# A change to a kernel

A Trainium2 kernel in Tile. Each change is traced through the code before it is run; then its result is given, and at the end why.

## The inputs

From the reference program:

~~~python
D_MODEL = 1024
BATCH = 1
SEQ = 2048
DEPTH = 1
HEAD_DIM = 64
BLOCK = 128
SWA_Q_HEADS = 8
SWA_KV_HEADS = 2
SWA_GROUP = SWA_Q_HEADS // SWA_KV_HEADS
WINDOW = 128
SWA_WIDTH = SWA_Q_HEADS * HEAD_DIM
KV_WIDTH = SWA_KV_HEADS * HEAD_DIM
LRU_WIDTH = D_MODEL // 4
LRU_BLOCKS = 8
LRU_BLOCK_W = LRU_WIDTH // LRU_BLOCKS
CONV_WIDTH = 4
LRU_C = 8.0
FOX_HEADS = 4
FOX_WIDTH = FOX_HEADS * HEAD_DIM
D_MIX = SWA_WIDTH + LRU_WIDTH + FOX_WIDTH
OFF_KA = SWA_WIDTH
OFF_VA = OFF_KA + KV_WIDTH
OFF_XB = OFF_VA + KV_WIDTH
OFF_GB = OFF_XB + LRU_WIDTH
OFF_QC = OFF_GB + LRU_WIDTH
OFF_KC = OFF_QC + FOX_WIDTH
OFF_VC = OFF_KC + FOX_WIDTH
OFF_FC = OFF_VC + FOX_WIDTH
IN_COLS = OFF_FC + FOX_HEADS
IN_SPLITS = (OFF_KA, OFF_VA, OFF_XB, OFF_GB, OFF_QC, OFF_KC, OFF_VC, OFF_FC)
N_GROUPS = 4
EXPERTS_PER_GROUP = 4
N_EXPERTS = N_GROUPS * EXPERTS_PER_GROUP
TOP_K = 2
D_EXPERT = 256
EPS = 1e-6
F32 = jnp.float32
kernel_name = 'hymba_style_hybrid_swa_rglru_fox_hmoe_adaln'
~~~

The reference program's inputs, by name, type and shape:

~~~text
x: float32 [1, 2048, 1024]
c: float32 [1, 1024]
w_mod: float32 [1, 1024, 6144]
b_mod: float32 [1, 6144]
norm_mix: float32 [1, 1024]
norm_ffn: float32 [1, 1024]
w_in: float32 [1, 1024, 2052]
w_out: float32 [1, 1024, 1024]
out_gain: float32 [1, 1024]
sinks: float32 [1, 8]
conv_w: float32 [1, 4, 256]
conv_b: float32 [1, 256]
lru_wa: float32 [1, 8, 32, 32]
lru_ba: float32 [1, 256]
lru_wx: float32 [1, 8, 32, 32]
lru_bx: float32 [1, 256]
lru_lam: float32 [1, 256]
fox_bf: float32 [1, 4]
w_router_group: float32 [1, 1024, 4]
b_router_group: float32 [1, 4]
w_router_expert: float32 [1, 1024, 16]
b_router_expert: float32 [1, 16]
w_gate: float32 [1, 16, 1024, 256]
w_up: float32 [1, 16, 1024, 256]
w_down: float32 [1, 16, 256, 1024]
norm_final: float32 [1024]
~~~

## The kernel

This version passes the check below. Parts that the changes do not touch are left out, as marked.

~~~python
import numpy as np
from contextlib import ExitStack
import concourse.bass as bass
import concourse.bacc as _bacc
import concourse.tile as _tile
from concourse import mybir as _mybir
from concourse._compat import with_exitstack
from concourse.bass_utils import run_bass_kernel_spmd as _run
F32 = _mybir.dt.float32
F32R = _mybir.dt.float32r
BF16 = _mybir.dt.bfloat16
I32 = _mybir.dt.int32
AF = _mybir.ActivationFunctionType
ALU = _mybir.AluOpType
AX = _mybir.AxisListType
PSUM = bass.MemoryType.PSUM
DRAM = bass.MemoryType.DRAM
D = 1024
S = 2048
NT = S // 128
NC = S // 512
KD = D // 128
NV = 6 * 64 + 4
NE = 16
NG = 4
NL = NE + NG
EPS = 1e-6
NEG = -1.0e30
def bview(ap, parts=128):
    return bass.AP(tensor=ap.tensor, offset=ap.offset, ap=[[0, parts]] + [list(a) for a in ap.ap][1:])
@with_exitstack
def tile_kernel(ctx, tc, A, out, dbg=None):
    nc = tc.nc
    dbg = dbg or {}
    pers = ctx.enter_context(tc.tile_pool(name="pers", bufs=1))
    dram = ctx.enter_context(tc.tile_pool(name="dram", bufs=1, space=DRAM))
    ps = ctx.enter_context(tc.tile_pool(name="ps", bufs=2, space=PSUM))
    V, G, ACT, PE, SP = nc.vector, nc.gpsimd, nc.scalar, nc.tensor, nc.sync
    def f32(ap):
        return ap.bitcast(F32)
    def mm(o, l, r, first, last):
        PE.matmul(o, l, r, start=first, stop=last)
    qa_d = dram.tile([2, 512, S], F32, name="qa_d")
    ka_d = dram.tile([2, 128, S], F32, name="ka_d")
    qc_d = dram.tile([2, 256, S], F32, name="qc_d")
    kc_d = dram.tile([2, 256, S], F32, name="kc_d")
    v_d = dram.tile([S, 768], F32, name="v_d")
    cum_d = dram.tile([4, S], F32, name="cum_d")
    y_d = dram.tile([8, 128, S], F32, name="y_d")
    mod_d = dram.tile([4, D], F32, name="mod_d")
    x1_d = dram.tile([S + 128, D], F32, name="x1_d")
    h2_d = dram.tile([S + 128, D], F32, name="h2_d")
    list_d = dram.tile([NL * S, 2], I32, name="list_d")
    jmp = pers.tile([128, 128], F32, name="jmp")
    G.iota(jmp, pattern=[[1, 128]], base=0, channel_multiplier=-1, allow_small_or_imprecise_dtypes=True)
    ident = pers.tile([128, 128], F32, name="ident")
    V.tensor_scalar(ident, jmp, 0.0, None, op0=ALU.is_equal)
    ones = pers.tile([128, 128], F32, name="ones")
    V.memset(ones, 1.0)
    def bank(tag):
        return ps.tile([128, 512], F32, name=tag, tag=tag, bufs={"sc": 3, "tp": 3, "pv": 2}[tag])
    def rsqrt(pool, v, r, n, tag):
        t = pool.tile([128, n], I32, name=tag + "_t", tag=tag + "_t")
        V.tensor_scalar(t, v.bitcast(I32), 1, None, op0=ALU.logical_shift_right)
        V.tensor_scalar(r.bitcast(I32), t, -1.0, 1597463007.0, op0=ALU.mult, op1=ALU.add)
        u = pool.tile([128, n], F32, name=tag + "_u", tag=tag + "_u")
        for _ in range(3):
            V.tensor_tensor(u, r, r, op=ALU.mult)
            V.scalar_tensor_tensor(u, u, -0.5, v, op0=ALU.mult, op1=ALU.mult)
            V.scalar_tensor_tensor(r, u, 1.5, r, op0=ALU.add, op1=ALU.mult)
    def softplus_neg(pool, z, o, n, tag):
        a = pool.tile([128, n], F32, name=tag + "_a", tag=tag + "_a")
        b = pool.tile([128, n], F32, name=tag + "_b", tag=tag + "_b")
        s2 = pool.tile([128, n], F32, name=tag + "_s2", tag=tag + "_s2")
        ACT.activation(a, z, AF.Abs)
        ACT.activation(a, a, AF.Exp, scale=-1.0)
        V.tensor_scalar(b, a, 2.0, None, op0=ALU.add)
        V.reciprocal(b, b)
        V.tensor_tensor(b, a, b, op=ALU.mult)
        V.tensor_tensor(s2, b, b, op=ALU.mult)
        V.tensor_scalar(a, s2, 2.0 / 17, None, op0=ALU.mult)
        for k in range(15, 1, -2):
            V.scalar_tensor_tensor(a, a, 2.0 / k, s2, op0=ALU.add, op1=ALU.mult)
        V.scalar_tensor_tensor(a, a, 2.0, b, op0=ALU.add, op1=ALU.mult)
        V.tensor_scalar(b, z, -1.0, 0.0, op0=ALU.mult, op1=ALU.max)
        V.tensor_tensor(o, a, b, op=ALU.add)
    def split(hi, lo, src, lo_eng=None):
        ACT.activation(hi, src, AF.Copy)
        (lo_eng or V).tensor_tensor(lo, src, f32(hi), op=ALU.subtract)
    H = S // 2
    with ExitStack() as p1:
        hp = p1.enter_context(tc.tile_pool(name="hT", bufs=1, reuse_waits="tile"))
        wk = p1.enter_context(tc.tile_pool(name="wk1", bufs=2, reuse_waits="tile"))
        hhi = [hp.tile([128, KD, 512], F32R, name=f"hhi{c}") for c in range(2)]
        hlo = [hp.tile([128, KD, 512], F32R, name=f"hlo{c}") for c in range(2)]
        AB = hp.tile([128, 16], F32, name="AB")
        halo = hp.tile([128, 2, 3], F32, name="halo")
        hlast = hp.tile([128, 2], F32, name="hlast")
        clast = hp.tile([32, 1], F32, name="clast")
        wg = hp.tile([128, 2, 2, 128], F32, name="wg")
        sp4 = hp.tile([128, 2], F32, name="sp4")
        sp8 = hp.tile([128, 2], F32, name="sp8")
        ca = hp.tile([128, KD], F32, name="ca")
        cT = hp.tile([128, KD], F32, name="cT")
        gm = hp.tile([128, KD], F32, name="gm")
        convp = hp.tile([128, 2, 5], F32, name="convp")
        lrub = hp.tile([128, 2, 3], F32, name="lrub")
        bf = hp.tile([128, 4], F32, name="bf")
# ... lines 109 to 114 left out
        def w_load(i):
            w = wk.tile([128, KD, 128], F32, name="wraw")
            SP.dma_start(w, A["w_inT"][i])
            return w
        def w_split(w):
            hi = wk.tile([128, KD, 128], F32R, name="whi", bufs=4)
            lo = wk.tile([128, KD, 128], F32R, name="wlo", bufs=4)
            split(hi, lo, w)
            return hi, lo
        xq = {}
        def x_load(hf, c):
            xq[hf, c] = []
            for t in range(4):
                x = wk.tile([128, D], F32, name="x", bufs=4)
                r0 = hf * H + c * 512 + t * 128
                SP.dma_start(x, A["x"][r0:r0 + 128, :])
                xq[hf, c].append(x)
        def x_norm(hf, c):
            ssq = wk.tile([128, 4], F32, name="ssq")
            rs = wk.tile([128, 4], F32, name="rs")
            for t, x in enumerate(xq[hf, c]):
                sq = wk.tile([128, D], BF16, name="sq", bufs=1)
                ACT.activation(sq, x, AF.Square, accum_out=ssq[:, t:t + 1])
            V.tensor_scalar(ssq, ssq, 1.0 / D, EPS, op0=ALU.mult, op1=ALU.add)
            rsqrt(wk, ssq, rs, 4, "rq")
            for t, x in enumerate(xq[hf, c]):
                G.tensor_scalar(x, x, rs[:, t:t + 1], 1.0, op0=ALU.mult, op1=ALU.mult)
        def x_k(hf, c, k):
            p = bank("tp")
            for t, x in enumerate(xq[hf, c]):
                PE.transpose(p[:, t * 128:(t + 1) * 128], x[:, k * 128:(k + 1) * 128], ident)
            h = wk.tile([128, 512], F32, name="hraw")
            V.tensor_scalar(h, p, AB[:, 8 + k:9 + k], AB[:, k:k + 1], op0=ALU.mult, op1=ALU.add)
            split(hhi[c][:, k, :], hlo[c][:, k, :], h, G if k % 2 else V)
        ACT.activation(ca, cT, AF.Silu)
        with tc.tile_pool(name="mod", bufs=1, reuse_waits="tile") as mp:
            acc = mp.tile([128, 2 * D], F32, name="acc")
# ... lines 152 to 154 left out
            for k in range(KD):
                w = mp.tile([128, 2 * D], F32, name="wm", bufs=4)
# ... lines 157 to 169 left out
            sp = mp.tile([128, 2], F32, name="sp")
            softplus_neg(mp, lrub[:, :, 2], sp, 2, "spl")
            V.tensor_scalar(sp4, sp, -4.0, None, op0=ALU.mult)
            V.tensor_scalar(sp8, sp, -8.0, None, op0=ALU.mult)
        lp = p1.enter_context(tc.tile_pool(name="lru", bufs=2, reuse_waits="tile"))
        vp = p1.enter_context(tc.tile_pool(name="vf", bufs=1, reuse_waits="tile"))
# ... lines 176 to 179 left out
        def proj(wh, wl, c):
            p = bank("sc")
            for k in range(KD):
                mm(p, wh[:, k, :], hhi[c][:, k, :], k == 0, False)
                mm(p, wh[:, k, :], hlo[c][:, k, :], False, False)
                mm(p, wl[:, k, :], hhi[c][:, k, :], False, k == KD - 1)
            return p
        lt = {}
        def xb_evac(c, h, p):
            b = lp.tile([128, 515], F32, name="xb", bufs=4)
            lt["xb", c, h] = b
            V.tensor_copy(b[:, 0:3], halo[:, h, :])
            ACT.activation(b[:, 3:515], p, AF.Copy)
            V.tensor_copy(halo[:, h, :], b[:, 512:515])
        def gb_evac(c, h, p):
            b = lp.tile([128, 512], F32, name="gb", bufs=4)
            lt["gb", c, h] = b
            ACT.activation(b, p, AF.Gelu_apprx_tanh)
        def lru_a(c, h):
            xb = lt["xb", c, h]
            xc = lp.tile([128, 512], F32, name="xc")
            lt["xc", c, h] = xc
            V.tensor_scalar(xc, xb[:, 0:512], convp[:, h, 0:1], convp[:, h, 4:5], op0=ALU.mult, op1=ALU.add)
            for k in range(1, 4):
                V.scalar_tensor_tensor(xc, xb[:, k:k + 512], convp[:, h, k:k + 1], xc, op0=ALU.mult, op1=ALU.add)
        def lru_b(c, h):
            ra = lp.tile([128, 512], F32, name="ra")
            lt["ra", c, h] = ra
            for g, dst in ((0, ra), (1, lt["xb", c, h][:, 0:512])):
                p = bank("pv")
                mm(p, wg[:, h, g, :], lt["xc", c, h], True, True)
                ACT.activation(dst, p, AF.Sigmoid, bias=lrub[:, h, g:g + 1])
        def lru_c(hf, c):
            tts = [lp.tile([128, 512], F32, name="tt") for h in range(2)]
            for h in range(2):
                ACT.activation(tts[h], lt["ra", c, h], AF.Tanh, scale=sp4[:, h:h + 1])
                ACT.activation(lt["ra", c, h], lt["ra", c, h], AF.Exp, scale=sp8[:, h:h + 1])
            for h in range(2):
                ACT.activation(tts[h], tts[h], AF.Sqrt, scale=-1.0)
            for h in range(2):
                tt, ra, xc, gb = tts[h], lt["ra", c, h], lt["xc", c, h], lt["gb", c, h]
                V.tensor_tensor(xc, xc, lt["xb", c, h][:, 0:512], op=ALU.mult)
                V.scalar_tensor_tensor(tt, ra, 1.0, tt, op0=ALU.add, op1=ALU.mult)
                V.tensor_tensor(xc, xc, tt, op=ALU.mult)
# ... lines 224 to 228 left out
        def mod_sec(sec):
            ac = wk.tile([128, D], F32, name="ac", bufs=1)
            G.memset(ac, 0.0)
            G.dma_start(ac[0:1, :], A["b_mod"][:, sec * D:(sec + 1) * D])
            for k in range(KD):
                w = wk.tile([128, D], F32, name="x", bufs=4)
                SP.dma_start(w, A["w_mod"][k * 128:(k + 1) * 128, sec * D:(sec + 1) * D])
                V.scalar_tensor_tensor(ac, w, ca[:, k:k + 1], ac, op0=ALU.mult, op1=ALU.add)
            return ac
        def mod_out(sec, ac):
            for n in range(2):
                sl = slice(n * 512, (n + 1) * 512)
                p = bank("pv")
                mm(p[0:32, :], ones[:, 0:32], ac[:, sl], True, True)
                r = wk.tile([1, 512], F32, name="hraw")
                ACT.activation(r, p[0:1, :], AF.Copy)
                if sec == 4:
                    g2 = wk.tile([1, 512], F32, name="hraw")
                    G.dma_start(g2, A["norm_ffn"][:, sl])
                    V.scalar_tensor_tensor(r, r, 1.0, g2, op0=ALU.add, op1=ALU.mult)
                G.dma_start(mod_d[sec - 2:sec - 1, sl], r)
        jobs = [(ka_d, 0, 1.0, 8)] + [(qa_d, i, 0.125, 9 + i) for i in range(4)] + \
               [(kc_d, 0, 1.0, 4), (kc_d, 1, 1.0, 5), (qc_d, 0, 0.125, 6), (qc_d, 1, 0.125, 7)]
        NJ = len(jobs)
        wvh = vp.tile([128, KD, NV], F32R, name="wvh")
        wvl = vp.tile([128, KD, NV], F32R, name="wvl")
        def wv_k(k):
            wv = vp.tile([128, NV], F32, name="wv", bufs=2)
            SP.dma_start(wv, A["w_vf"][k * 128:(k + 1) * 128, :])
            split(wvh[:, k, :], wvl[:, k, :], wv)
        for hf in range(2):
            for c in range(2):
                for i in range(4):
                    p = proj(*wt[i], c)
                    if i < 2:
                        xb_evac(c, i, p)
                    else:
                        gb_evac(c, i - 2, p)
                    if c == 0:
# ... lines 268 to 274 left out
                        if i >= 2:
                            lru_a(0, i - 2)
                    else:
                        if i == 0:
                            lru_b(0, 0), lru_b(0, 1)
                        elif i == 2:
                            lru_c(hf, 0)
                            nxt = w_split(w_load(jobs[0][3]))
                        else:
                            raw = w_load(jobs[1][3])
            acs = {}
            for j, (dst, ct, scl, _) in enumerate(jobs):
# ... lines 287 to 291 left out
                for c in range(2):
                    p = proj(wh, wl, c)
                    hi = wk.tile([128, 512], F32R, name="ehi")
                    lo = wk.tile([128, 512], F32R, name="elo")
# ... lines 296 to 298 left out
                    for s, e in ((0, hi), (1, lo)):
                        SP.dma_start(dst[s, ct * 128:(ct + 1) * 128, o:o + 512], f32(e))
                    if j == 0 and c == 0:
                        lru_a(1, 0), lru_a(1, 1)
                    if j == 0 and c == 1:
                        lru_b(1, 0), lru_b(1, 1)
                    if j == 1 and c == 0:
                        lru_c(hf, 1)
                    if hf == 0 and c == 0 and 3 <= j <= 6:
                        mod_out(j - 1, acs[j - 1])
                    if hf == 0 and c == 1 and 2 <= j <= 5:
                        acs[j] = mod_sec(j)
                    if j >= 5:
                        wv_k((j - 5) * 2 + c)
                    if hf == 0 and j == 7 and c == 1:
                        x_load(1, 0)
                    if hf == 0 and j == 8 and c == 0:
                        x_norm(1, 0)
            fz = vp.tile([128, 8, 4], F32, name="fz")
            if hf == 0:
                wt = []
            for t in range(8):
# ... lines 321 to 328 left out
                v = wk.tile([128, 6, 2, 64], F32R, name="v")
# ... lines 330 to 335 left out
                if hf == 0:
                    if t < 4:
                        wt.append(w_split(w_load(t)))
                    if t >= 4 and t < 7:
                        for k in range((t - 4) * 3, min(KD, (t - 3) * 3)):
                            x_k(1, 0, k)
                    if t == 7:
                        x_load(1, 1)
            lf = vp.tile([128, 8, 32], F32, name="lf")
            V.memset(lf, 0.0)
            lz = vp.tile([128, 32], F32, name="lz")
            softplus_neg(vp, fz.rearrange("p t h -> p (t h)"), lz, 32, "spf")
            V.tensor_copy(lf[:, :, 0:4], lz.rearrange("p (t h) -> p t h", h=4))
            zz = vp.tile([32, 4, 128], F32, name="zz")
            V.memset(zz, 1.0)
            V.memset(zz[:, :, 0:1], 0.0)
            for c in range(2):
# ... lines 353 to 355 left out
                ls = wk.tile([32, 512], F32, name="hraw")
                V.tensor_tensor_scan(ls, zz.rearrange("p t k -> p (t k)"), p[0:32, :], 0.0, op0=ALU.mult, op1=ALU.add)
                l3 = ls.rearrange("p (t k) -> p t k", k=128)
                of = vp.tile([32, 5], F32, name="of")
                V.tensor_copy(of[:, 0:1], clast)
                V.tensor_tensor_scan(of[:, 1:5], zz[:, 0, 1:5], l3[:, :, 127], clast, op0=ALU.mult, op1=ALU.add)
                V.tensor_copy(clast, of[:, 4:5])
                cs = wk.tile([32, 4, 128], F32, name="hraw")
                V.tensor_tensor(cs, l3, of[:, 0:4].unsqueeze(2).to_broadcast([32, 4, 128]), op=ALU.add)
                o = hf * H + c * 512
                G.dma_start(cum_d[:, o:o + 512], cs[0:4].rearrange("p t k -> p (t k)"))
    with ExitStack() as p2:
        cn = p2.enter_context(tc.tile_pool(name="swac", bufs=1, reuse_waits="tile"))
        wk = p2.enter_context(tc.tile_pool(name="wk2", bufs=2, reuse_waits="tile"))
        dist = cn.tile([128, 256], F32, name="dist")
        G.iota(dist, pattern=[[-1, 256]], base=128, channel_multiplier=1, allow_small_or_imprecise_dtypes=True)
        msk = cn.tile([128, 256], F32, name="msk")
        msk2 = cn.tile([128, 256], F32, name="msk2")
# ... lines 374 to 376 left out
        bias = cn.tile([128, 8, 256], F32, name="bias")
        for h in range(8):
            V.scalar_tensor_tensor(bias[:, h, :], dist, -(2.0 ** -(h + 1)), msk, op0=ALU.mult, op1=ALU.add)
        sink = cn.tile([128, 8], F32, name="sink")
        G.dma_start(sink, bview(A["sinks"]))
        def swa_load(c):
            kh = wk.tile([128, 2, 512], F32R, name="skh", bufs=3)
            kl = wk.tile([128, 2, 512], F32R, name="skl", bufs=3)
            qt = wk.tile([128, 8, 512], F32R, name="qt")
            va = wk.tile([128, 4, 256], F32R, name="va", bufs=3)
            sl = slice(c * 512, (c + 1) * 512)
            for s, kt in ((0, kh), (1, kl)):
                for r in (0, 64):
                    SP.dma_start(f32(kt[r:r + 64]), ka_d[s][:, sl].rearrange("(v c) t -> c v t", c=64))
                SP.dma_start(f32(qt[s * 64:s * 64 + 64]), qa_d[s][:, sl].rearrange("(h c) t -> c h t", c=64))
            SP.dma_start(f32(va), v_d[sl, 0:256].rearrange("(t p) c -> p t c", p=128))
            return kh, kl, qt, va
        def swa_unit(n, kv, cur, prv, yst):
            qo = (n % 4) * 128
            t = wk.tile([128, 4, 256], F32, name="st", bufs=4)
            mx = wk.tile([128, 4], F32, name="mx", bufs=4)
            rs = wk.tile([128, 4], F32, name="rsum", bufs=4)
            es = wk.tile([128, 4], F32, name="es", bufs=4)
            blk = []
            if n > 0:
                blk.append((0, prv if n % 4 == 0 else cur, ((n - 1) % 4) * 128))
            blk.append((1, cur, qo))
            o = blk[0][0] * 128
            for gp in range(2):
                sc = bank("sc").rearrange("p (g k) -> p g k", g=2)
                for gi in range(2):
                    h = kv * 4 + gp * 2 + gi
                    if n > 0 and n % 4:
                        k0 = ((n - 1) % 4) * 128
                        mm(sc[:, gi, :], cur[2][:, h, qo:qo + 128], cur[0][:, kv, k0:k0 + 256], True, False)
                        mm(sc[:, gi, :], cur[2][:, h, qo:qo + 128], cur[1][:, kv, k0:k0 + 256], False, True)
                    else:
                        for b, src, k0 in blk:
                            for x in range(2):
# ... lines 416 to 422 left out
            V.tensor_tensor(es, sink[:, kv * 4:kv * 4 + 4], mx, op=ALU.subtract)
            V.tensor_scalar(mx, mx, -1.0, None, op0=ALU.mult)
            for g in range(4):
                ACT.activation(t[:, g, o:], t[:, g, o:], AF.Exp, bias=mx[:, g:g + 1], accum_out=rs[:, g:g + 1])
# ... lines 427 to 432 left out
            for b, src, k0 in blk:
# ... lines 434 to 436 left out
                hi = wk.tile([128, 512], F32R, name="pthi", bufs=3)
                lo = wk.tile([128, 512], F32R, name="ptlo", bufs=3)
# ... lines 439 to 443 left out
            tmp = wk.tile([128, 2, 128], F32, name="ytmp")
            for r, q in ((0, 64), (64, 0)):
                b = r // 64
                ACT.activation(tmp[r:r + 64], p4[q:q + 64, :, b, :], AF.Copy)
                V.tensor_tensor(yst[r:r + 64, kv * 2:kv * 2 + 2, qo:qo + 128], p4[r:r + 64, :, b, :], tmp[r:r + 64], op=ALU.add)
        prv = cur = None
        for c in range(NC):
            prv, cur = cur, swa_load(c)
            yst = wk.tile([128, 4, 512], F32, name="yst")
# ... lines 453 to 456 left out
    with ExitStack() as p2:
        hd = p2.enter_context(tc.tile_pool(name="fox", bufs=6, reuse_waits="tile"))
        wk = p2.enter_context(tc.tile_pool(name="wk3", bufs=2, reuse_waits="tile"))
        cmask = wk.tile([128, 128], F32, name="cmask", bufs=1)
        V.tensor_scalar(cmask, jmp, 0.0, NEG, op0=ALU.is_gt, op1=ALU.mult)
        def fox_load(h, c):
            q = hd.tile([128, 512], F32R, name="fq", bufs=2)
            kh = hd.tile([128, 512], F32R, name="fkh")
            kl = hd.tile([128, 512], F32R, name="fkl")
            v = hd.tile([128, 4, 128], F32R, name="fv")
            b = hd.tile([128, 512], F32, name="fb")
# ... lines 468 to 476 left out
        def fox_row(hb, i):
            c, r = i // 4, i % 4
            q = hb[c][0][:, r * 128:(r + 1) * 128]
            row = wk.tile([128, S], F32, name="row", bufs=8)
            bd = wk.tile([128, 128], F32, name="bd")
            mx = wk.tile([128, 2], F32, name="fmx", bufs=4)
# ... lines 483 to 485 left out
            for cc in range(c + 1):
                n = 512 if cc < c else (r + 1) * 128
                sc = bank("sc")
                mm(sc[:, 0:n], q, hb[cc][1][:, 0:n], True, False)
                mm(sc[:, 0:n], q, hb[cc][2][:, 0:n], False, True)
                full = n if cc < c else n - 128
                segs = [(0, full, hb[cc][4][:, 0:full])] if full else []
                if cc == c:
                    segs.append((full, 128, bd))
# ... lines 495 to 500 left out
            ng = mx[:, a:a + 1]
            V.tensor_scalar(ng, prev, -1.0, None, op0=ALU.mult)
            rs = wk.tile([128, 1], F32, name="frs", bufs=4)
            ACT.activation(row[:, 0:n], row[:, 0:n], AF.Exp, bias=ng, accum_out=rs)
# ... lines 505 to 507 left out
        def fox_out(h, c, hb, rows):
            pv = bank("pv")
            nj = 4 * c + 4
            for j in range(nj):
# ... lines 512 to 516 left out
                hi = wk.tile([128, 512], F32R, name="pthi", bufs=3)
                lo = wk.tile([128, 512], F32R, name="ptlo", bufs=3)
                split(hi[:, n0:], lo[:, n0:], p[:, n0:])
                vt = hb[j // 4][3][:, j % 4, :]
                PE.matmul(pv[:, n0:], vt, hi[:, n0:], start=j == 0, stop=False, skip_group_check=True)
                PE.matmul(pv[:, n0:], vt, lo[:, n0:], start=False, stop=j == nj - 1, skip_group_check=True)
            tmp = wk.tile([128, 512], F32, name="ftmp")
            yo = wk.tile([128, 512], F32, name="fyo")
            r = (h % 2) * 64
            q = 64 - r
            ACT.activation(tmp[r:r + 64], pv[q:q + 64], AF.Copy)
            V.tensor_tensor(yo[r:r + 64], pv[r:r + 64], tmp[r:r + 64], op=ALU.add)
            SP.dma_start(y_d[6 + h // 2][r:r + 64, c * 512:(c + 1) * 512], yo[r:r + 64])
        for h in range(4):
            hb = []
            for c in range(NC):
                hb.append(fox_load(h, c))
                rows = [fox_row(hb, 4 * c + r) for r in range(4)]
                fox_out(h, c, hb, rows)
    nreg = []
    with ExitStack() as p3:
        cn = p3.enter_context(tc.tile_pool(name="p3c", bufs=1, reuse_waits="tile"))
        wk = p3.enter_context(tc.tile_pool(name="p3w", bufs=2, reuse_waits="tile"))
        li = cn.tile([128, NL, 16, 2], I32, name="li")
        V.memset(li, 0)
        G.iota(li[:, :, :, 0], pattern=[[0, NL], [0, 16]], base=S, channel_multiplier=1)
        for e in range(NL):
            SP.dma_start(list_d[e * S:(e + 1) * S, :].rearrange("(p j) w -> p (j w)", p=128),
                         li[:, e].rearrange("p j w -> p (j w)"))
        zt = cn.tile([128, D], F32, name="zt")
        V.memset(zt, 0.0)
        SP.dma_start(h2_d[S:S + 128, :], zt)
        SP.dma_start(x1_d[S:S + 128, :], zt)
        gate_m = cn.tile([128, D], F32, name="gate_m")
        A2 = cn.tile([128, D], F32, name="A2")
        B2 = cn.tile([128, D], F32, name="B2")
        for t, i in ((gate_m, 0), (B2, 1), (A2, 2)):
            SP.dma_start(t, bview(mod_d[i:i + 1, :]))
        og = cn.tile([128, 8], F32, name="og")
        SP.dma_start(og, A["out_gainT"])
        wr = cn.tile([128, KD, 20], F32, name="wr")
        SP.dma_start(wr, A["w_rtT"])
        br = cn.tile([128, 20], F32, name="br")
        SP.dma_start(br, bview(A["b_rt"]))
        iom = cn.tile([128, 4], F32, name="iom")
        G.iota(iom, pattern=[[1, 4]], base=-4, channel_multiplier=0, allow_small_or_imprecise_dtypes=True)
        ebase = cn.tile([128, NL], F32, name="ebase")
        G.iota(ebase, pattern=[[S, NL]], base=0, channel_multiplier=0, allow_small_or_imprecise_dtypes=True)
        vals = cn.tile([128, NT, 3, 2], I32, name="vals")
        V.memset(vals, 0)
        G.iota(vals[:, :, :, 0], pattern=[[128, NT], [0, 3]], base=0, channel_multiplier=1)
        before = cn.tile([128, 128], F32, name="before")
        V.tensor_scalar(before, jmp, 0.0, None, op0=ALU.is_gt)
        cumM = cn.tile([128, NL], F32, name="cumM")
        V.memset(cumM, 0.0)
        inv = cn.tile([128, 3], F32, name="inv")
# ... lines 573 to 575 left out
        for k in range(8):
            raw = wk.tile([128, D], F32, name="woraw")
            SP.dma_start(raw, A["w_out"][k * 128:(k + 1) * 128, :])
            V.scalar_tensor_tensor(raw, raw, og[:, k:k + 1], gate_m, op0=ALU.mult, op1=ALU.mult)
            hi = cn.tile([128, D], F32R, name=f"wohi{k}")
            lo = cn.tile([128, D], F32R, name=f"wolo{k}")
            split(hi, lo, raw)
            wo.append((hi, lo))
        GRP = ((0, 4), (4, 6), (6, 8))
        for t in range(NT):
            r0 = t * 128
            x = wk.tile([128, D], F32, name="x3")
            SP.dma_start(x, A["x"][r0:r0 + 128, :])
            if t % 2 == 0:
                yr = wk.tile([128, 8, 256], F32, name="yr")
                SP.dma_start(yr, y_d[:, :, r0:r0 + 256].rearrange("c p t -> p c t"))
            yt = yr[:, :, (t % 2) * 128:(t % 2) * 128 + 128]
            yh = wk.tile([128, 8, 128], F32R, name="yh")
            yl = wk.tile([128, 8, 128], F32R, name="yl")
            split(yh, yl, yt, G)
            sq = wk.tile([128, 8, 128], F32, name="sq3", bufs=1)
            ACT.activation(sq, yt, AF.Square)
            sg = wk.tile([128, 4, 128], F32, name="sg", bufs=1)
# ... lines 599 to 604 left out
            v3 = wk.tile([128, 3], F32, name="v3")
            V.tensor_tensor(v3, pst[:, 0:3], inv, op=ALU.mult)
            V.tensor_scalar(v3, v3, EPS, None, op0=ALU.add)
            r3 = wk.tile([128, 3], F32, name="r3")
            rsqrt(wk, v3, r3, 3, "rq3")
            x1 = wk.tile([128, D], F32, name="x1")
            src = x
            for g, (a, b) in enumerate(GRP):
# ... lines 613 to 620 left out
                src = x1
            SP.dma_start(x1_d[r0:r0 + 128, :], x1)
            ss = wk.tile([128, 1], F32, name="ss")
            junk = wk.tile([128, D], BF16, name="junk", bufs=1)
            ACT.activation(junk, x1, AF.Square, accum_out=ss)
            V.tensor_scalar(ss, ss, 1.0 / D, EPS, op0=ALU.mult, op1=ALU.add)
            rs = wk.tile([128, 1], F32, name="rs3")
            rsqrt(wk, ss, rs, 1, "rq1")
            h2 = wk.tile([128, D], F32, name="h2")
# ... lines 630 to 632 left out
            hT = wk.tile([128, KD, 128], F32, name="hT3")
# ... lines 634 to 641 left out
            def small(n, name):
                return wk.tile([128, n], F32, name=name, tag="r_" + name)
            def first_max(p, m, oh, name):
                c = small(4, name + "c")
                V.scalar_tensor_tensor(c, p, m, iom, op0=ALU.is_ge, op1=ALU.mult)
                j = small(1, name + "j")
                V.tensor_reduce(j, c, axis=AX.X, op=ALU.min)
                V.tensor_scalar(oh, iom, j, None, op0=ALU.is_equal)
            def softmax4(src, dst, m, name):
                ng, sm = small(1, name + "n"), small(1, name + "s")
                V.tensor_reduce(ng, src, axis=AX.X, op=ALU.max, negate=True)
                ACT.activation(dst, src, AF.Exp, bias=ng, accum_out=sm)
                V.reciprocal(sm, sm)
                V.tensor_scalar(dst, dst, sm, None, op0=ALU.mult)
                V.tensor_reduce(m, dst, axis=AX.X, op=ALU.max)
            lg = small(20, "lg")
            V.tensor_tensor(lg, pl[:, 0:20], br, op=ALU.add)
# ... lines 659 to 665 left out
            ine = small(4, "ine")
            V.tensor_reduce(ine, sel.rearrange("p (l g) -> p l g", l=4), axis=AX.X, op=ALU.add)
            pe = small(4, "pe")
            m2 = small(2, "m2")
# ... lines 670 to 672 left out
            V.scalar_tensor_tensor(pe, oh[:, 0:4], -2.0, pe, op0=ALU.mult, op1=ALU.add)
            V.tensor_reduce(m2[:, 1:2], pe, axis=AX.X, op=ALU.max)
            first_max(pe, m2[:, 1:2], oh[:, 4:8], "f2")
            sw = small(1, "sw")
# ... lines 677 to 679 left out
            M = small(32, "M")
            for s in range(2):
                V.tensor_tensor(M[:, s * 16:s * 16 + 16].rearrange("p (g l) -> p g l", g=4),
                                ohg.unsqueeze(2).to_broadcast([128, 4, 4]),
                                oh[:, s * 4:s * 4 + 4].unsqueeze(1).to_broadcast([128, 4, 4]), op=ALU.mult)
            Ms = small(NL, "Ms")
            V.tensor_tensor(Ms[:, 0:16], M[:, 0:16], M[:, 16:32], op=ALU.add)
            V.tensor_copy(Ms[:, 16:20], ohg)
            pr = bank("pv")
            mm(pr[:, 0:NL], before, Ms, True, False)
            mm(pr[:, 0:NL], ones, cumM, False, True)
            pos = small(NL, "pos")
            V.tensor_tensor(pos, pr[:, 0:NL], ebase, op=ALU.add)
            V.tensor_tensor(cumM, cumM, Ms, op=ALU.add)
            df = small(3, "df")
# ... lines 695 to 699 left out
            di = wk.tile([128, 3, 3], I32, name="di")
# ... lines 701 to 705 left out
            V.tensor_tensor(di[:, 0, :], di[:, 0, :], di[:, 1, :], op=ALU.bitwise_or)
            for s in range(3):
                G.indirect_dma_start(out=list_d[:, :], out_offset=bass.IndirectOffsetOnAxis(ap=di[:, 0, s:s + 1], axis=0),
                                     in_=vals[:, t, s, :], in_offset=None)
        pc = bank("pv")
        mm(pc[:, 0:NL], ones, cumM, True, True)
        ci = pers.tile([1, NL], I32, name="ci")
        V.tensor_copy(ci, pc[0:1, 0:NL])
        for e in range(NL):
            nreg.append(nc.values_load(ci[0:1, e:e + 1], min_val=0, max_val=S))
    with ExitStack() as p4:
        wp = p4.enter_context(tc.tile_pool(name="p4w", bufs=2, reuse_waits="tile"))
        wk = p4.enter_context(tc.tile_pool(name="p4k", bufs=1, reuse_waits="tile"))
        yp = p4.enter_context(tc.tile_pool(name="p4y", bufs=2, reuse_waits="tile"))
        gate_f = wk.tile([128, D], F32, name="gate_f")
        SP.dma_start(gate_f, bview(mod_d[3:4, :]))
        nf = wk.tile([128, D], F32, name="nf")
        SP.dma_start(nf, bview(A["norm_final"]))
        xh = [wk.tile([128, KD, 128], F32R, name=f"xh{i}") for i in range(3)]
        xl = [wk.tile([128, KD, 128], F32R, name=f"xl{i}") for i in range(3)]
        xg = [wk.tile([128, D], F32, name=f"xg{i}") for i in range(2)]
        LT = [wk.tile([128, NT, 2], I32, name=f"LT{i}") for i in range(2)]
        LG = wk.tile([128, NT, 2], I32, name="LG")
        PI = [wk.tile([128, 1], I32, name=f"PI{i}") for i in range(2)]
        hid = wk.tile([128, 256], F32, name="hid")
        hh = wk.tile([128, 2, 128], F32R, name="hh")
        hl = wk.tile([128, 2, 128], F32R, name="hl")
        W = [[wk.tile([128, KD, 512], F32R, name=f"wgh{i}"), wk.tile([128, KD, 512], F32R, name=f"wgl{i}"),
              wk.tile([128, 2, D], F32R, name=f"wdh{i}"), wk.tile([128, 2, D], F32R, name=f"wdl{i}")] for i in range(2)]
        raws = {}
        def list_load(dst, e):
            SP.dma_start(dst.rearrange("p j w -> p (j w)"), list_d[e * S:(e + 1) * S, :].rearrange("(p j) w -> p (j w)", p=128))
        def w_fetch(e):
            raws[e] = []
            for k in range(KD):
                raw = wp.tile([128, 512], F32, name="graw", bufs=8)
                SP.dma_start(raw[:, 0:256], A["w_gate"][e, k * 128:(k + 1) * 128, :])
                SP.dma_start(raw[:, 256:512], A["w_up"][e, k * 128:(k + 1) * 128, :])
                raws[e].append(raw)
            for k in range(2):
                raw = wp.tile([128, D], F32, name="draw")
                SP.dma_start(raw, A["w_down"][e, k * 128:(k + 1) * 128, :])
                raws[e].append(raw)
        def w_splits(e):
            gh, gl, dh, dl = W[e % 2]
            for k in range(KD):
                split(gh[:, k, :], gl[:, k, :], raws[e][k], G if k % 2 else V)
            for k in range(2):
                split(dh[:, k, :], dl[:, k, :], raws[e][KD + k])
        def gather(dst, idx):
            G.indirect_dma_start(out=dst, out_offset=None, in_=h2_d[:, :],
                                 in_offset=bass.IndirectOffsetOnAxis(ap=idx, axis=0))
        def x_T(src, i):
            for hf in range(2):
                p = bank("tp")
                for k in range(4):
                    PE.transpose(p[:, k * 128:(k + 1) * 128], src[:, (hf * 4 + k) * 128:(hf * 4 + k + 1) * 128], ident)
                sl = slice(hf * 4, hf * 4 + 4)
                split(xh[i][:, sl, :], xl[i][:, sl, :], p.rearrange("p (k t) -> p k t", k=4))
        def down(w, idx):
            yo = yp.tile([128, D], F32, name="yo")
            for n in range(2):
                sl = slice(n * 512, (n + 1) * 512)
                pd = bank("sc")
                for k in range(2):
                    mm(pd, hh[:, k, :], w[2][:, k, sl], k == 0, False)
                    mm(pd, hh[:, k, :], w[3][:, k, sl], False, False)
                    mm(pd, hl[:, k, :], w[2][:, k, sl], False, k == 1)
                V.tensor_tensor(yo[:, sl], pd, gate_f[:, sl], op=ALU.mult)
            G.indirect_dma_start(out=x1_d[:, :], out_offset=bass.IndirectOffsetOnAxis(ap=idx, axis=0),
                                 in_=yo, in_offset=None, compute_op=ALU.add)
        def body(e, t):
            w = W[e % 2]
            lt = LT[e % 2]
            more = t == 0 and e + 1 < NE
            if t + 1 < NT:
                gather(xg[1], lt[:, t + 1, 0:1])
            if more:
                list_load(LT[(e + 1) % 2], e + 1)
                gather(xg[0], LT[(e + 1) % 2][:, 0, 0:1])
            xi = 0 if t == 0 else 1 + t % 2
            pg = bank("pv")
            for k in range(KD):
                mm(pg, xh[xi][:, k, :], w[0][:, k, :], k == 0, False)
                mm(pg, xh[xi][:, k, :], w[1][:, k, :], False, False)
                mm(pg, xl[xi][:, k, :], w[0][:, k, :], False, k == KD - 1)
            ACT.activation(hid, pg[:, 0:256], AF.Silu)
            V.scalar_tensor_tensor(hid, hid, lt[:, t, 1:2].bitcast(F32), pg[:, 256:512], op0=ALU.mult, op1=ALU.mult)
            if t + 1 < NT:
                x_T(xg[1], 1 + (t + 1) % 2)
            if t:
                down(w, lt[:, t - 1, 0:1])
            elif e:
                down(W[(e - 1) % 2], PI[(e - 1) % 2])
            V.tensor_copy(PI[e % 2], lt[:, t, 0:1])
            p = bank("tp")
            for k in range(2):
                PE.transpose(p[:, k * 128:(k + 1) * 128], hid[:, k * 128:(k + 1) * 128], ident)
            split(hh, hl, p[:, 0:256].rearrange("p (k t) -> p k t", k=2))
            if more:
                x_T(xg[0], 0)
                w_splits(e + 1)
                if e + 2 < NE:
                    w_fetch(e + 2)
        def chain(e, t):
            if t < NT:
                with tc.If(nreg[e] > t * 128):
                    body(e, t)
                    chain(e, t + 1)
        def fin(t):
            x = yp.tile([128, D], F32, name="x5")
            G.indirect_dma_start(out=x, out_offset=None, in_=x1_d[:, :],
                                 in_offset=bass.IndirectOffsetOnAxis(ap=LG[:, t, 0:1], axis=0))
            ss = yp.tile([128, 1], F32, name="ss5")
            junk = yp.tile([128, D], BF16, name="junk5", bufs=1)
            ACT.activation(junk, x, AF.Square, accum_out=ss)
            V.tensor_scalar(ss, ss, 1.0 / D, EPS, op0=ALU.mult, op1=ALU.add)
            rs = yp.tile([128, 1], F32, name="rs5")
            rsqrt(yp, ss, rs, 1, "rq5")
            V.scalar_tensor_tensor(x, x, rs, nf, op0=ALU.mult, op1=ALU.mult)
            G.indirect_dma_start(out=out, out_offset=bass.IndirectOffsetOnAxis(ap=LG[:, t, 0:1], axis=0),
                                 in_=x, in_offset=None, bounds_check=S - 1, oob_is_err=False)
        def fin_chain(g, t):
            if t < NT:
                with tc.If(nreg[NE + g] > t * 128):
                    fin(t)
                    fin_chain(g, t + 1)
        w_fetch(0)
        list_load(LT[0], 0)
        gather(xg[0], LT[0][:, 0, 0:1])
        x_T(xg[0], 0)
        w_splits(0)
        w_fetch(1)
        for e in range(NE):
            body(e, 0)
            if e and e % 4 == 0:
                list_load(LG, NE + e // 4 - 1)
                fin_chain(e // 4 - 1, 0)
            chain(e, 1)
        down(W[(NE - 1) % 2], PI[(NE - 1) % 2])
        list_load(LG, NL - 1)
        fin_chain(NG - 1, 0)
    def dump(name, ap):
        if name in dbg:
            SP.dma_start(dbg[name], ap)
    for nm, t in (("qa", qa_d), ("ka", ka_d), ("qc", qc_d), ("kc", kc_d), ("v", v_d), ("cum", cum_d), ("mod", mod_d)):
        dump(nm, t[tuple(slice(None) for _ in t.shape)])
    dump("yb", y_d[4:6])
    dump("ya", y_d[0:4])
    dump("yc", y_d[6:8])
    dump("h2", h2_d[0:S, :])
def _layout(i):
    i = {k: np.asarray(v) for k, v in i.items()}
    o = {}
    o["x"] = i["x"][0]
    o["cT"] = np.ascontiguousarray(i["c"].reshape(KD, 128).T)
    o["w_mod"] = i["w_mod"][0]
    o["b_mod"] = i["b_mod"]
    o["norm_mixT"] = np.ascontiguousarray(i["norm_mix"].reshape(KD, 128).T)
    o["norm_ffn"] = i["norm_ffn"]
    w = i["w_in"][0]
    offs = [768, 896, 1024, 1152, 1536, 1664, 1280, 1408, 512, 0, 128, 256, 384]
    o["w_inT"] = np.stack([np.ascontiguousarray(w[:, a:a + 128].reshape(KD, 128, 128).transpose(1, 0, 2)) for a in offs])
    wv = np.concatenate([w[:, 640:768], w[:, 1792:2048], w[:, 2048:2052]], axis=1)
    o["w_vf"] = np.ascontiguousarray(wv)
    cv = np.concatenate([i["conv_w"][0], i["conv_b"]], axis=0)
    o["convT"] = np.ascontiguousarray(cv.reshape(5, 2, 128).transpose(2, 1, 0))
    lr = np.stack([i["lru_ba"][0], i["lru_bx"][0], i["lru_lam"][0]])
# ... lines 874 to 879 left out
    o["out_gainT"] = np.ascontiguousarray(i["out_gain"].reshape(8, 128).T)
    wr = np.concatenate([i["w_router_group"][0], i["w_router_expert"][0]], axis=1)
    o["w_rtT"] = np.ascontiguousarray(wr.reshape(KD, 128, 20).transpose(1, 0, 2))
    o["b_rt"] = np.concatenate([i["b_router_group"], i["b_router_expert"]], axis=1)
    for k in ("w_gate", "w_up", "w_down"):
        o[k] = i[k][0]
    o["norm_final"] = i["norm_final"][None, :]
    return o
def kernel(**inputs):
    arrays = _layout(inputs)
    nc = _bacc.Bacc("TRN2", target_bir_lowering=False, num_devices=1)
    aps = {k: nc.dram_tensor("in_" + k, v.shape, _mybir.dt.from_np(v.dtype), kind="ExternalInput").ap()
           for k, v in arrays.items()}
    out = nc.dram_tensor("out_0_dram", (S, D), F32, kind="ExternalOutput").ap()
    with _tile.TileContext(nc) as tc:
        tile_kernel(tc, aps, out)
    r = _run(nc, [{"in_" + k: v for k, v in arrays.items()}], core_ids=[0])
    return np.asarray(r.results[0]["out_0_dram"]).reshape(1, S, D)
~~~

## The check

Each version is built for the chip and then run in the instruction-level simulator with its race detector on. The run must end, and the outputs must be finite and agree with the reference within bounds. A version can fail by a data race, a semaphore race, a deadlock, NaN or inf, wrong values, a read of memory that it has not written, or a refusal by the build. The simulator fills memory that was never written with NaN and refuses most reads of bytes that still belong to an earlier tile. Tile gives a tile its slot at its first write; tiles of one tag take their slots in the order in which the code first writes them, while other ready work may be reordered; a deadlock over slots is found when the kernel is built.

## Change 1, to the kernel above

~~~diff
--- before.py
+++ after.py
@@ -724,7 +724,7 @@
         xh = [wk.tile([128, KD, 128], F32R, name=f"xh{i}") for i in range(3)]
         xl = [wk.tile([128, KD, 128], F32R, name=f"xl{i}") for i in range(3)]
         xg = [wk.tile([128, D], F32, name=f"xg{i}") for i in range(2)]
-        LT = [wk.tile([128, NT, 2], I32, name=f"LT{i}") for i in range(2)]
+        LT = [wk.tile([128, NT, 2], I32, name=f"LT{i}") for i in range(3)]
         LG = wk.tile([128, NT, 2], I32, name="LG")
         PI = [wk.tile([128, 1], I32, name=f"PI{i}") for i in range(2)]
         hid = wk.tile([128, 256], F32, name="hid")
@@ -733,6 +733,7 @@
         W = [[wk.tile([128, KD, 512], F32R, name=f"wgh{i}"), wk.tile([128, KD, 512], F32R, name=f"wgl{i}"),
               wk.tile([128, 2, D], F32R, name=f"wdh{i}"), wk.tile([128, 2, D], F32R, name=f"wdl{i}")] for i in range(2)]
         raws = {}
+        last_add = {}
         def list_load(dst, e):
             SP.dma_start(dst.rearrange("p j w -> p (j w)"), list_d[e * S:(e + 1) * S, :].rearrange("(p j) w -> p (j w)", p=128))
         def w_fetch(e):
@@ -762,7 +763,7 @@
                     PE.transpose(p[:, k * 128:(k + 1) * 128], src[:, (hf * 4 + k) * 128:(hf * 4 + k + 1) * 128], ident)
                 sl = slice(hf * 4, hf * 4 + 4)
                 split(xh[i][:, sl, :], xl[i][:, sl, :], p.rearrange("p (k t) -> p k t", k=4))
-        def down(w, idx):
+        def down(w, idx, g):
             yo = yp.tile([128, D], F32, name="yo")
             for n in range(2):
                 sl = slice(n * 512, (n + 1) * 512)
@@ -772,17 +773,22 @@
                     mm(pd, hh[:, k, :], w[3][:, k, sl], False, False)
                     mm(pd, hl[:, k, :], w[2][:, k, sl], False, k == 1)
                 V.tensor_tensor(yo[:, sl], pd, gate_f[:, sl], op=ALU.mult)
-            G.indirect_dma_start(out=x1_d[:, :], out_offset=bass.IndirectOffsetOnAxis(ap=idx, axis=0),
-                                 in_=yo, in_offset=None, compute_op=ALU.add)
+            i = G.indirect_dma_start(out=x1_d[:, :], out_offset=bass.IndirectOffsetOnAxis(ap=idx, axis=0),
+                                     in_=yo, in_offset=None, compute_op=ALU.add)
+            if g:
+                tc.declare_no_dep(i.ins, group=f"fin{g - 1}", reason="tokens of another group")
+            tc.add_to_no_dep_group(f"add{g}", i.ins)
+            last_add[g] = i.ins
         def body(e, t):
             w = W[e % 2]
-            lt = LT[e % 2]
+            lt = LT[e % 3]
             more = t == 0 and e + 1 < NE
             if t + 1 < NT:
                 gather(xg[1], lt[:, t + 1, 0:1])
             if more:
-                list_load(LT[(e + 1) % 2], e + 1)
-                gather(xg[0], LT[(e + 1) % 2][:, 0, 0:1])
+                gather(xg[0], LT[(e + 1) % 3][:, 0, 0:1])
+                if e + 2 < NE:
+                    list_load(LT[(e + 2) % 3], e + 2)
             xi = 0 if t == 0 else 1 + t % 2
             pg = bank("pv")
             for k in range(KD):
@@ -794,9 +800,9 @@
             if t + 1 < NT:
                 x_T(xg[1], 1 + (t + 1) % 2)
             if t:
-                down(w, lt[:, t - 1, 0:1])
+                down(w, lt[:, t - 1, 0:1], e // 4)
             elif e:
-                down(W[(e - 1) % 2], PI[(e - 1) % 2])
+                down(W[(e - 1) % 2], PI[(e - 1) % 2], (e - 1) // 4)
             V.tensor_copy(PI[e % 2], lt[:, t, 0:1])
             p = bank("tp")
             for k in range(2):
@@ -807,15 +813,27 @@
                 w_splits(e + 1)
                 if e + 2 < NE:
                     w_fetch(e + 2)
+            if t == 0 and e >= 4:
+                g = e // 4 - 1
+                if e % 4 == 0:
+                    list_load(LG, NE + g)
+                else:
+                    for u in range(2 * (e % 4) - 2, 2 * (e % 4)):
+                        fin(g, u)
         def chain(e, t):
             if t < NT:
                 with tc.If(nreg[e] > t * 128):
                     body(e, t)
                     chain(e, t + 1)
-        def fin(t):
+        def fin(g, t):
             x = yp.tile([128, D], F32, name="x5")
-            G.indirect_dma_start(out=x, out_offset=None, in_=x1_d[:, :],
-                                 in_offset=bass.IndirectOffsetOnAxis(ap=LG[:, t, 0:1], axis=0))
+            i = G.indirect_dma_start(out=x, out_offset=None, in_=x1_d[:, :],
+                                     in_offset=bass.IndirectOffsetOnAxis(ap=LG[:, t, 0:1], axis=0))
+            if g + 1 < NG:
+                tc.declare_no_dep(i.ins, group=f"add{g + 1}", reason="tokens of another group")
+                tc.add_manual_dep(i.ins, last_add[g].name, _mybir.DependencyInfo(
+                    _mybir.DependencyClass.Sync, _mybir.DependencyReason.DATA), reason="the group's last sum")
+            tc.add_to_no_dep_group(f"fin{g}", i.ins)
             ss = yp.tile([128, 1], F32, name="ss5")
             junk = yp.tile([128, D], BF16, name="junk5", bufs=1)
             ACT.activation(junk, x, AF.Square, accum_out=ss)
@@ -828,23 +846,25 @@
         def fin_chain(g, t):
             if t < NT:
                 with tc.If(nreg[NE + g] > t * 128):
-                    fin(t)
+                    fin(g, t)
                     fin_chain(g, t + 1)
         w_fetch(0)
         list_load(LT[0], 0)
+        list_load(LT[1], 1)
         gather(xg[0], LT[0][:, 0, 0:1])
         x_T(xg[0], 0)
         w_splits(0)
         w_fetch(1)
         for e in range(NE):
             body(e, 0)
-            if e and e % 4 == 0:
-                list_load(LG, NE + e // 4 - 1)
-                fin_chain(e // 4 - 1, 0)
             chain(e, 1)
-        down(W[(NE - 1) % 2], PI[(NE - 1) % 2])
+            if e > 4 and e % 4 == 3:
+                fin_chain(e // 4 - 1, 6)
+        down(W[(NE - 1) % 2], PI[(NE - 1) % 2], NG - 1)
         list_load(LG, NL - 1)
-        fin_chain(NG - 1, 0)
+        for u in range(4):
+            fin(NG - 1, u)
+        fin_chain(NG - 1, 4)
     def dump(name, ap):
         if name in dbg:
             SP.dma_start(dbg[name], ap)
~~~

### Trace

1. The hunks, in order.
- `LT` grows from 2 to 3 tiles of [128, 16, 2] I32 in pool `p4k` (128 B per partition more).
- `last_add = {}` is a new Python dict.
- `down` takes `g`. Its accumulate DMA into `x1_d` is declared free of group `fin{g-1}` when `g > 0`, joins `add{g}` and is stored in `last_add[g]`.
- `body`: `lt = LT[e % 3]`; `gather(xg[0])` reads `LT[(e+1)%3]`; `list_load` fetches expert e+2; the `down` calls pass `e // 4` or `(e-1) // 4`.
- End of `body(e,0)`, e ≥ 4: loads `LG` when e%4 == 0, else calls `fin(g,u)` twice, outside any `If`.
- `fin(g,t)`: the gather of `x1_d` is declared free of `add{g+1}`, gets a Sync edge on `last_add[g]` when g+1 < 4, and joins `fin{g}`.
- Main: `list_load(LT[1], 1)` is added; `fin_chain` starts at 6 after `chain(e,1)` for e = 7, 11, 15; group 3 gets four unconditional `fin`, then a chain from 4.

2. Is each `LT` slot written before it is read? The prologue writes LT0 = list 0 and LT1 = list 1.
- `body(0,0)`: reads LT0, gathers with LT1, loads list 2 into LT2.
- `body(1,0)`: reads LT1, gathers with LT2, loads list 3 into LT0. The last readers of LT0 are in `chain(0,1)`, earlier in the code.
- e = 13: loads list 15 into LT0. e = 14: gathers with LT0 and loads nothing (16 < 16 is false). e = 15: `lt` = LT0.

The deferred `down` for e−1 indexes through `PI[(e-1)%2]`, not through the slot being reloaded. None of these tiles is in a no-dep group, so the ring closes.

3. Does every finish tile run once?
- Group 0: `LG` loads at e = 4; u = 0,1 at e = 5; u = 2,3 at e = 6; u = 4,5 at e = 7; the chain covers 6..15 after `chain(7,1)`. The next `LG` load is at e = 8, after all of them, and is a tracked overwrite.
- Groups 1 and 2 repeat this at e = 8..11 and e = 12..15.
- Group 3: u = 0..3, then the chain from 4.

Coverage is complete.

4. Is `last_add[g]` the last sum of group g? For g = 0 the final `down` is the deferred one in `body(4,0)`, with `(4-1)//4 = 0`, traced at top level before the first `fin(0,0)` at e = 5. For g = 1 it is in `body(8,0)`, for g = 2 in `body(12,0)`. The key always exists. Earlier adds of group g precede it through the tracked write-after-write on `x1_d`: `down` drops only `fin{g-1}`. Group 3 takes no declaration in `fin`, so its gather keeps the tracked order behind the final `down`. Real rows of group g hold their full sum when read.

5. Are the groups' real rows disjoint? `Ms[:, 16:20]` is `ohg`, and each expert mask is `ohg` times `oh`, so a token sits in one group and in experts of that group only. The lines forming `ohg` and `di` are left out. On the printed lines, the reason "tokens of another group" holds for real tokens.

6. Does it hold for padding? `G.iota(li[:, :, :, 0], pattern=[[0, NL], [0, 16]], base=S, channel_multiplier=1)` fills every list with S + p, stored as `(p j) w`. List position p·16 + j defaults to row 2048 + p, in all 20 lists alike. `list_load` reads with the same `(p j)` view, so an unfilled entry of column t on partition p points at row 2048 + p of `x1_d`. How `di` maps a position to a row is in lines left out. Whatever the map, a filled count below the number of entries read leaves padding entries.
- `down`: `x1_d[idx] += yo` runs on all 128 partitions. An expert holds 4096/16 = 256 tokens on average, and its last tile is full only if the count is a multiple of 128. So adds of group g+1 read and write rows 2048 + p.
- `fin`: the gather passes no `bounds_check`; only the store to `out` has `bounds_check=S - 1`. u = 0..5 reads 768 entries for groups that average 2048/4 = 512 tokens. With 500 tokens in group 0, u = 3 is partly padding and u = 4, 5 read all of rows 2048..2175. Three groups of 768 exceed 2048, so at least one of groups 0..2 reads padding for any input.

7. What orders these two accesses? Take `body(7,0)`. `down(W[0], PI[0], 1)` adds the last tile of expert 6, padding rows included, and joins `add1`. Then `fin(0,4)` and `fin(0,5)` gather padding rows and are declared free of `add1`. Their manual edge points at the add in `body(4,0)`, not at this one. Indirect paths:
- `x5` and `yo` are different tags; the reuse of `x5` waits on earlier `fin` stores, not on an add.
- `LG` was written at e = 4.
- No `If` boundary lies between the two: both are top-level code of one `body`.
- Both issue from GpSimd. The Trainium skill, DMA: Bandwidth & Descriptors, states that two DMAs through one engine or queue are not ordered and that only the completion semaphore shows the data has landed. The gather has no wait on that semaphore.

So a write and a read of rows 2048 + p of `x1_d` stand unordered. The same pair recurs at e = 5, 6, 9..11 and 13..15 wherever the column holds padding. In the old code `fin` kept its tracked dependency on every add traced before it; the declaration removes that wait for the adds of group g+1.

8. Do the values suffer? Rows 2048.. start as `zt` zeros. Padding weight is 0 from `V.memset(li, 0)`, so `hid` and `yo` are 0 there: `h2_d` padding rows are zero too. The sum stays 0, `ss` becomes EPS, `rsqrt` is finite, and the store drops index ≥ 2048 with `oob_is_err=False`. No NaN, no unwritten read and no wrong output arise; the overlap is one of addresses only.

9. The build. Space grows by 128 B. The `add{g}` groups hold instructions inside `If` bodies, and `fin` inside `fin_chain` takes a manual edge to an instruction outside its block. The Trainium skill does not say how the builder treats either. Group `fin0` is named by `down(..., 1)` in `chain(4,1)` before it has members, and `add1` may likewise be small at first use. A refusal is possible but not shown by the printed lines. `x5` has 2 slots and is written in order, each freed by its own store, so no slot cycle forms.

10. Weighing. The one fault shown by printed lines is the unordered accumulate and gather on the shared padding rows of `x1_d`. It needs only a partition that is padding both in an expert's last tile and in an unconditional finish column, which the counts make near certain. A build refusal would come earlier but rests on unknown behaviour. A pass needs the detector to honour the declaration or to miss indirect rows. The forecast is a data race in DRAM.

Verdict before the run: it fails with a data race (chance of passing: 42 in 100).

### Result

The version failed with a data race.

~~~text
RaceCondition: Single-core race (core 0)
READ(x1_d_71) without proper synchronization with prior op WRITE(x1_d_71) that updates DMASW4_49 to 592, but this READ only waited on DMASW4_49 >= 576. Both are SDMA packets (numbered per (queue, engine) ring, over the whole run, in the order their producers registered them): prior is packet #130 on SWDGE queue 0 (qPoolDynamic) engine 0; current is packet #131 on SWDGE queue 0 (qPoolDynamic) engine 0: same ring (engine 0), but no packet from #130 up to (not including) #131 carries DMB, and a bit on the later packet itself orders nothing before it. Remedy: DMB on the earlier packet (or one betw [cut]
Prior Instruction I-19840 :  PL DMACopy wait:S[DVE_49]>=3276 out=[dt.float32@x1_d_71_set:[[1024, 2176], [1, 1024]]] in=[dt.float32@yo_19821_set:[[1024, 128], [1, 1024]], dt.int32@PI1_12529_set:[[1, 128], [1, 1]], R[Pool_last_index_19838]] queue=qPoolDynamic mode=Copy oob_is_err=True cce_op=AluOpType.add single_packet=False ant_dge_precooked=False  update:S[DMASW4_49]+=16
Current Instruction I-19938 :  PL DMACopy wait:S[DMASW2_49]>=592 out=[dt.float32@x5_19935_set:[[1024, 128], [1, 1024]]] in=[dt.float32@x1_d_71_set:[[1024, 2176], [1, 1024]], dt.int32@LG_12527_set+6:[[32, 128], [1, 1]], R[Pool_last_index_19936]] queue=qPoolDynamic mode=Copy oob_is_err=True cce_op=AluOpType.bypass single_packet=False ant_dge_precooked=False  update:S[DMASW5_49]+=16
~~~

## Trying a fix

Steps 6 and 7 found it: `PI1` and `LG+6` mean the deferred add, then `fin(g, 3)`, at e = 6, 10 or 14; 576 misses the add's 592. The repair gives group lists separate padding rows, because expert and group padding share rows 2048 + p.

~~~diff
--- before.py
+++ after.py
@@ -49,5 +49,5 @@
     y_d = dram.tile([8, 128, S], F32, name="y_d")
     mod_d = dram.tile([4, D], F32, name="mod_d")
-    x1_d = dram.tile([S + 128, D], F32, name="x1_d")
+    x1_d = dram.tile([S + 256, D], F32, name="x1_d")
     h2_d = dram.tile([S + 128, D], F32, name="h2_d")
     list_d = dram.tile([NL * S, 2], I32, name="list_d")
@@ -541,4 +541,5 @@
         V.memset(li, 0)
         G.iota(li[:, :, :, 0], pattern=[[0, NL], [0, 16]], base=S, channel_multiplier=1)
+        G.iota(li[:, NE:NL, :, 0], pattern=[[0, NG], [0, 16]], base=S + 128, channel_multiplier=1)
         for e in range(NL):
             SP.dma_start(list_d[e * S:(e + 1) * S, :].rearrange("(p j) w -> p (j w)", p=128),
@@ -548,4 +549,5 @@
         SP.dma_start(h2_d[S:S + 128, :], zt)
         SP.dma_start(x1_d[S:S + 128, :], zt)
+        SP.dma_start(x1_d[S + 128:S + 256, :], zt)
         gate_m = cn.tile([128, D], F32, name="gate_m")
         A2 = cn.tile([128, D], F32, name="A2")
~~~

Expert padding adds now touch rows 2048 to 2175, while group padding gathers read rows 2176 to 2303, which are zeroed once and never added to. Real rows of different groups are already disjoint, so the declarations become true. DRAM grows by 512 KiB, and the store still drops every padding index. The remaining risk is a second fault in the declared or manual edges around the `If` blocks, which the first race hid; a pass is likelier. Chance of passing: 77 in 100.

The patched version passed the check.

The run confirms that rows 2176 to 2303 for group padding remove the reported pair, and that no second fault shows under this check; the patched version was not run on a chip. It is a cure of the race: no wait is added between the adds and the finish gathers, the overlap and the whole change stay, and the price is 512 KiB of DRAM, one more `G.iota` and one more DMA of zeros. That real rows of different groups are disjoint rests on the left-out `ohg` and `di` lines.

## Why change 1 failed

The rule, from the Trainium skill, DMA: Bandwidth & Descriptors: a DMA that reads bytes an earlier DMA writes needs a wait on the earlier one's completion semaphore. Sharing a queue and an engine does not order a read after an earlier write. Before the change, the tracked dependency of `fin`'s gather on every add traced before it supplied that wait.

By the code only the checker objects: padding adds write zero over zero, and `bounds_check=S - 1` drops those rows (chip not run).

The trace in hindsight. Steps 6 and 7 decided it and hold. Step 7 worked `body(7,0)` with `PI[0]`; the reported pair fits its list of recurrences. Step 5 and the 500-token example of step 6 rested on left-out lines (`ohg`, `di`). The count 3 × 768 = 2304 > 2048 in step 6 leans on them too, since it takes each token to be in one group only. The runs settle step 9: the build accepted the groups and the manual edge. The first run settles step 10: the detector reported the pair despite the declaration. The trace named no second fault, and the patched version showed none.

To carry over. When a change declares two indirect DMAs on one DRAM tensor independent because their real indices are disjoint, check where the padding entries of both index lists point. A dummy row that both touch and at least one writes makes the declaration false, even if the values there never change.
